# A change to a kernel

A Trainium2 kernel in raw Bass. Each change is traced through the code before it is run; then its result is given, and at the end why.

## The inputs

From the reference program:

~~~python
D_MODEL = 1024
BATCH = 1
SEQ = 256
DEPTH = 1
PLE_DIM = 256
MIX_WIDTH = D_MODEL
HG_WIDTH = D_MODEL // 2
HG_HEADS = 4
HG_DK = HG_WIDTH // HG_HEADS
HG_DV = HG_WIDTH // HG_HEADS
HG_CHUNK = 64
SB_WIDTH = MIX_WIDTH - HG_WIDTH
SB_HEADS = 8
SB_DH = SB_WIDTH // SB_HEADS
SB_BLOCK = 128
D_FF = -(-8 * D_MODEL // (3 * 256)) * 256
IN_COLS = 4 * HG_WIDTH + 3 * SB_WIDTH
EPS = 1e-6
D_MIX = D_MODEL
D_LRU = D_MIX // 2
LRU_HEADS = 8
LRU_HEAD_DIM = D_LRU // LRU_HEADS
CONV_WIDTH = 4
LRU_C = 8.0
D_GLA = D_MIX - D_LRU
GLA_HEADS = 4
GLA_DV = D_GLA // GLA_HEADS
GLA_DK = GLA_DV // 2
GLA_GATE_RANK = 16
GLA_GATE_NORM = 16.0
GLA_CHUNK = 64
N_GROUPS = 4
EXPERTS_PER_GROUP = 8
N_EXPERTS = N_GROUPS * EXPERTS_PER_GROUP
TOP_K = 2
D_EXPERT = D_MODEL // 2
MOE_BLOCK = 256
D_IN_PROJ = 2 * D_LRU + 2 * GLA_HEADS * GLA_DK + 2 * D_GLA + GLA_GATE_RANK
_drawn_inputs = setup_inputs
def setup_inputs(seed=0):
    out = dict(first_inputs(seed))
    for name, value in second_inputs(seed + 1).items():
        if name != "x":
            out[name + "_2"] = value
    return out
def setup_inputs(seed=0):
    import zlib
    import numpy as np
    out = dict(_drawn_inputs(seed))
    spreads = {}
    factors = {'conv_b_2': 3.393,
     'lru_br_2': 23.312,
     'lru_bi_2': 7.56,
     'gla_ba_2': 8.0,
     'b_coarse_2': 28.581,
     'b_fine_2': 8.0}
    for name, (base, spread) in spreads.items():
        noise = np.random.default_rng([zlib.crc32(name.encode()), seed]).standard_normal(out[name].shape)
        drawn = base * np.exp(spread * noise) if base else spread * noise
        out[name] = __import__('jax').numpy.asarray(drawn.astype(out[name].dtype))
    for name, factor in factors.items():
        out[name] = (out[name] * factor).astype(out[name].dtype)
    return out
~~~

## The kernel

This version passes the check below. Parts that the changes do not touch are left out, as marked.

~~~python
from contextlib import ExitStack
import concourse.bass as bass
from concourse import mybir
F32 = mybir.dt.float32
F32R = mybir.dt.float32r
I32 = mybir.dt.int32
U32 = mybir.dt.uint32
ALU = mybir.AluOpType
ACT = mybir.ActivationFunctionType
AX = mybir.AxisListType
P = 128
EPS = 1e-6
# ... lines 13 to 15 left out
def build_program(nc, d, out):
    T, D = d["x"].shape[1:]
    KT = D // P
# ... lines 19 to 35 left out
    NE, _, DE = d["w_gate_2"].shape[1:]
# ... lines 37 to 42 left out
    NBUF = 3
    NO = -(-NE // NBUF) * NBUF
    CH = 2048
    assert (T, D, DE, NE) == (256, 1024, 512, 32) and HW == 512
    ctx = ExitStack()
    with ctx:
# ... lines 49 to 52 left out
        for norm, sq_pairs, out_tiles in (
                ("n1", 0, 0), ("nhg", 2, 0), ("nsb", 2, 0), ("npost", 4, KT), ("nffn", 4, 0),
                ("nfpost", 2, 2), ("nmix2", 4, KT), ("nffn2", 4, KT)):
            for part in parts:
                shared[f"{norm}_{part}"] = (f"norm_{part}", parts[part])
                parts[part] += 1 if norm != "nfpost" else 0 if part == "ss" else TT
# ... lines 59 to 63 left out
        for layers in ((("proj1", IN1 // 512), ("proj2", IN2 // 512)),
                       (("wout1", D // 512), ("pgate", D // 512), ("wout2", D // 512))):
            group, rounds = layers[0][0], 0
            for layer, n in layers:
                for j in range(2):
                    shared[f"{layer}_full{j}"] = (f"{group}_slot{j}_full", 16 * rounds)
# ... lines 70 to 75 left out
        for layer, n in (("wout1", 6), ("ffn", KT), ("pgate", 4), ("proj2", KT), ("wout2", 4)):
            for part in ("hi", "lo"):
                shared[f"{layer}_src_{part}"] = (f"src_{part}", done)
            done += n
        FREE = {"act": ["proj1_out0", "proj1_out1", "wout1_out0", "wout1_out1"],
                "dve": ["hid_ready"],
                "pe": ["down_done", "tr_done", "gu_half", "gu_done", "yw_done"]}
# ... lines 83 to 87 left out
        for engine, steps in (
                ("act_a", (("gain_ready", 1), ("x_hi", 8), ("hT_ready", 4), ("vec_ready", 2), ("pT_ready", 1), ("lb_ready", 2),
                           ("csig_ready", 1), ("hg_sig", 4), ("vtok_ready", 4),
                           ("half_kept", 2 * (levels - 1)), ("a_ready", 8),
                           ("pp_out", 4))),
                ("act_b", (("lam", 3), ("glr_out", 1), ("ga", 5), ("ge_ready", 4),
                           ("lgate_out", 8), ("lru_a", 1), ("lru_th", 1), ("gv_out", 2),
                           ("lru_root", 1), ("gelu_tanh", 2), ("og_out", 2), ("og_sq", 2),
                           ("og_rms", 1), ("ec_ready", 1), ("h2tok", 4),
                           ("e21_ready", 1), ("xs_out", 8), ("last_root", 1), ("fin_ss", 2), ("fin_rms", 2),
                           ("fin_sc", 2))),
                ("dve_a", (("x_lo", 8), ("lbd_ready", 1), ("csil_ready", 1), ("crep_ready", 8), ("f_ready", 4),
                           ("q_ready", 1), ("k_ready", 4), ("hgate_ready", 4), ("z_out", 8),
                           ("sx_ready", 8), ("hg_mul", 2), ("mix_out", 4),
                           ("h1_ready", 4), ("ffn_col", 1), ("q_col", 3), ("y_tok", 1), ("h2_ready", 8),
                           ("h3_ready", 4))),
                ("dve_b", (("gs_ready", 1), ("lam_v", 3), ("conv0", 8), ("gs2_ready", 1), ("conv1", 8), ("ls_ready", 1),
                           ("b64_ready", 8), ("b256_ready", 2), ("la_ready", 4), ("gi_ready", 1),
                           ("a2_ready", 1), ("lru_m", 1), ("u_ready", 1), ("lru_h", 4),
                           ("gelu_y", 2), ("og_rinv", 1), ("og_part", 2),
# ... lines 108 to 114 stand in the diff
                          ("ohg_done", 2), ("osb_done", 2), ("mix_first", 1), ("npost_bc", 1), ("nffn_col", 1),
                          ("pp_first", 1), ("y_done", TT), ("pp_second", 1), ("yT_done", 4), ("pp_done", 2),
                          ("nmix2_bc", 1))),
                ("pe_b", (("glr_done", 1), ("ga_done", 1), ("lgate_done", 2), ("gl_done", 6),
                          ("gv_done", 2), ("og_done", 2), ("og_ss", 1), ("og_rows", 1),
                          ("crow_done", 1), ("lg_done", 1), ("rank_done", 1), ("gt2_rows", 1), ("xs_done", 8),
                          ("slot_rows", 1), ("comb_done", 1)))):
            done = 0
            for name, n in steps:
                shared[name] = (f"{engine}_steps", done)
                done += n
        sems = {}
        def sem(name):
            name, _ = shared.get(name, (name, 0))
            if name not in sems:
                sems[name] = ctx.enter_context(nc.semaphore(name))
            return sems[name]
# ... lines 132 to 163 left out
        ones = sb("ones", [P, T])
# ... lines 165 to 185 left out
        VO, at = {}, 0
# ... lines 187 to 192 left out
        bank = [ctx.enter_context(nc.psum_tensor(f"bank{i}", [P, 512], F32)) for i in range(4)]
# ... lines 194 to 210 left out
        def upto(name, value=1):
            _, before = shared.get(name, (name, 0))
            return sem(name), value + before
# ... lines 214 to 218 left out
        wout1 = ("wout1", d["w_out"][0], D // 256, (2, 3), (4, 5, 10, 12), None, SRC_LO)
        pgate = ("pgate", d["ple_gate"][0], D // 256, (2, 3), (6, 7, 8, 9), (2, 3), SRC_LO)
        proj2 = ("proj2", d["w_in_2"][0], IN2 // 256, (0, 1), (10, 4, 6, 7), (0, 1), SRC_HI)
        wout2 = ("wout2", d["w_out_2"][0], D // 256, (2, 3), (5, 8, 9, 11), (2, 3), SRC_LO)
# ... lines 223 to 225 left out
        def sp_load(sp, layer, i, j):
            name, w, _, sl = layer[:4]
            sp.dma_start(slot[sl[j]].rearrange("p (k n) -> p k n", k=KT),
                         w.rearrange("(k p) n -> p k n", p=P)[:, :, bass.ds(i * 512 + j * 256, 256)]
                         ).then_inc(sem(f"{name}_full{j}"), 16)
# ... lines 231 to 241 left out
        def sp_rest(sp, layer):
            name, n = layer[0], layer[2]
            with sp.Fori(1, n // 2) as i:
# ... lines 245 to 250 left out
        def act_hi(act, layer, i, j):
            name, sl, parts = layer[0], layer[3], layer[4]
            act.wait_ge(*upto(f"{name}_full{j}", i * 16 + 16))
            for h in range(2):
                c = slice(h * HALF, (h + 1) * HALF)
                act.activation(slot_r[parts[2 * j]][:, c], slot[sl[j]][:, c], ACT.Copy
                               ).then_inc(sem(f"{name}_hi{j}"), 1)
        def dve_lo(dve, layer, i, j):
            name, sl, parts = layer[0], layer[3], layer[4]
            for h in range(2):
                c = slice(h * HALF, (h + 1) * HALF)
# ... lines 262 to 271 left out
        def act_dense(act, layer, dst, func=ACT.Copy):
# ... lines 273 to 276 left out
            with act.Fori(1, n // 2) as i:
# ... lines 278 to 284 left out
        def dve_dense(dve, layer):
            with dve.Fori(1, layer[2] // 2) as i:
# ... lines 287 to 300 left out
        def pe_chunk(pe, b, parts, at, name, ready=None, between=None):
            w_hi, w_lo = slot_r[parts[0]], slot_r[parts[1]]
            x_hi, x_lo = (R24_r[:, a:a + KT * T] for a in at)
            def step(t, k, start):
                c = slice(k * 256 + t * P, k * 256 + (t + 1) * P)
# ... lines 306 to 324 left out
        def pe_dense(pe, layer, ready):
# ... lines 326 to 332 left out
            with pe.Fori(1, n // 2) as i:
# ... lines 334 to 352 left out
        def pe_norm(pe, name, n, squares, out):
            for k in range(n):
                if k % 2 == 0:
                    pe.wait_ge(*upto(f"{name}_sq", k // 2 + 1))
                mm = pe.matmul(out, ones[:, 0:P], tile(squares, k),
# ... lines 358 to 372 left out
        def pe_token_norm(pe, name, squares):
            for k in range(KT):
                if k % 2 == 0:
                    pe.wait_ge(*upto(f"{name}_sq", k // 2 + 1))
                for g in range(4):
                    mm = pe.matmul(token_ss(name)[g * 32:(g + 1) * 32, :], ones[:, 0:32],
# ... lines 379 to 393 left out
        def act_token_root(act, name, src):
            act.activation(token_rms(name), src, ACT.Sqrt, bias=epsc[:, :], scale=1.0 / D
# ... lines 396 to 411 left out
        n1_diag = mixin[:, D:D + T]
# ... lines 413 to 416 left out
        def gu_part(part, name, h):
            at = ("gate", "up").index(name) * 256
            return part[:, h * CH:(h + 1) * CH].rearrange("p (k n) -> p k n", n=512)[:, :, at:at + 256]
# ... lines 420 to 423 left out
        def y_part(t, h=0, n=2):
            return y_tok[:, t * D + h * 512:t * D + (h + n) * 512].rearrange("p (g n) -> p g n", g=n)
# ... lines 426 to 449 left out
        NL = NG + NE
        lg = vrow[:, 0:TT * NL]
        wg, cm = SV4[:, 0:KT * NL], SV4[:, 512:512 + KT * NL]
# ... lines 453 to 459 left out
        tbl = sb("tbl", [1, NV5 * NO + 1], I32)
        EID, START, COUNT, NW_AT, WB_AT = (i * NO for i in range(NV5))
# ... lines 462 to 473 left out
        table = bank[2][:, 256:256 + NV5 * NO + 1]
        y_out, scrap = mixin, Whi[:, 0:2 * D]
        def fin_acc(n, t):
            return acc[:, 2 * n:2 * n + 2, t * 256:(t + 1) * 256]
        def fin_half(region, t, n):
            return region[:, t * D + n * 512:t * D + (n + 1) * 512].rearrange("p (g n) -> p g n", g=2)
# ... lines 480 to 483 left out
        evals = pT[0:NE, 16:16 + NV5]
        ordkey = pT[0:NE, 24:25]
        perm = pT[0:NE, 32:32 + NO]
        permv = pT[0:NE, 72:72 + NV5 * NO + 1]
        gt2band = pT[:, 256:512]
        oh, yp_hi, yp_lo = (T4_r[:, i * 256:(i + 1) * 256] for i in range(3))
        slot_ix, past = SV4[:, 384:384 + NO * NWIN], SV4[:, 384 + NO * NWIN:384 + 2 * NO * NWIN]
        ix_now, wt_now = small[:, 60:61], small[:, 61:62]
        slot_diag = [S4[:, 512 + n * P:512 + (n + 1) * P] for n in range(4)]
        slot_diag += [SX2[:, n * P:(n + 1) * P] for n in range(4)]
        gt2_diag = G4
        xw = S4[:, 0:KT * WIN]
        sil, hid = V4[2 * WIN:P, 0:256], V4[2 * WIN:P, 256:512]
        hidw = V4[:, 256:512]
        hidT, yb = SV4[:, 0:P], SV4[:, P:P + 256]
        WSZ = KT * DE
# ... lines 500 to 505 stand in the diff
        NC1 = 3 * len(LEVELS) + 4
        tot = {1: T4[:, :]}
        for n, L in enumerate(LEVELS[1:]):
            tot[L] = rms[:, 1024 - 1024 // 2 ** n:1024 - 1024 // 2 ** (n + 1)]
        def level_q(li):
            return qd[li % 3]
        def level_k(li):
            return kd[li % 3] if li else tile(projR, 4, 4)
        def blocks(ap, L):
            return ap.rearrange("p (n l) -> p n l", l=2 * L)
        def mod_row(b):
            return slot[9][:, (b - 1) * 512:b * 512] if b else mixin[:, 0:512]
        def further_windows(e, windows, window):
            with e.If(windows > 1):
                with e.Fori(0, NWIN, 4) as a:
                    with e.If(windows > a + 1):
                        with e.Fori(0, 4, 2) as b:
                            with e.If(windows > a + b + 1):
                                with e.Fori(1, 3) as c:
# ... lines 525 to 528 left out
        def gu_bank(w):
            return bank[0 if w is not None else 1]
# ... lines 531 to 535 left out
        def load_next(e, now, seen, i, par, windows):
            following = e.value_load(tbl[0:1, bass.ds(i * NBUF + (NW_AT + par + 1), 1)],
# ... lines 538 to 545 left out
        ADA_B = 6 * D // CH
# ... lines 547 to 563 left out
        def _(sp):
# ... lines 565 to 658 left out
                sp.dma_start(mx[(n % 2) * 64:(n % 2) * 64 + 64, (n // 2) * KT:(n // 2 + 1) * KT],
                             row.rearrange("a (p k) -> a p k", k=KT)).then_inc(sem("mx_in"), 16)
            for n in range(2):
                sp.dma_start(mx[:, (2 + n) * KT:(3 + n) * KT],
                             d["b_ada_2"][0:1, (3 + n) * D:(4 + n) * D].rearrange("a (p k) -> (a p) k", k=KT)
                             ).then_inc(sem("mx_in"), 16)
            sp.dma_start(mx[:, 4 * KT:5 * KT], d["g_ffn_2"][0:1, :].rearrange("a (p k) -> (a p) k", k=KT)
                         ).then_inc(sem("mx_in"), 16)
            for c in range(4, len(PROJ2_ORDER)):
                proj2_load(sp, c)
            for j in range(2):
                sp.wait_ge(*upto(f"proj2_lo{j}", IN2_FULL // 512 * 2))
            wv = wcf[:, 0:KT * NL].rearrange("p (k n) -> p k n", k=KT)
            sp.dma_start(wv[:, :, 0:NG], d["w_coarse_2"][0].rearrange("(k p) n -> p k n", p=P)
                          ).then_inc(sem("rw_in"), 16)
            sp.dma_start(wv[:, :, NG:NL], d["w_fine_2"][0].rearrange("(k p) n -> p k n", p=P)
                          ).then_inc(sem("rw_in"), 16)
# ... lines 676 to 716 stand in the diff
                    number = sp.value_load(tbl[0:1, bass.ds(i * NBUF + (EID + par), 1)],
# ... lines 718 to 733 stand in the diff
                sp.dma_start(out[0][t * P:(t + 1) * P, :], y_out[:, t * D:(t + 1) * D]
                             ).then_inc(sem("stored"), 16)
            sp.wait_ge(*upto("stored", 16 * TT))
        @block.gpsimd
        def _(pool):
            pool.memset(ones[:, :], 1.0).then_inc(sem("ones_set"), 1)
            pool.memset(ident[:, :], 0.0).then_inc(sem("c0"), 1)
            pool.memset(ntri_ge[:, :], -1.0).then_inc(sem("c0"), 1)
            pool.memset(tri_lt[:, :], 1.0).then_inc(sem("c0"), 1)
            pool.memset(epsc[:, :], EPS).then_inc(sem("c0"), 1)
            pool.memset(nones[:, :], -1.0).then_inc(sem("c0"), 1)
            pool.memset(bigm[:, :], 0.0).then_inc(sem("c0"), 1)
            pool.memset(lmask[:, :, :], 0.0).then_inc(sem("c0"), 1)
            pool.wait_ge(*upto("c0", 7))
            pool.affine_select(out=ident[:, :], in_=ident[:, :], compare_op=ALU.not_equal, fill=1.0,
                               base=0, pattern=[[-1, P]], channel_multiplier=1
# ... lines 750 to 818 left out
            pool.memset(kept[0:NBUF, :], 1.0).then_inc(sem("moe_const"), 1)
# ... lines 820 to 844 left out
            for dst, per_tile in ((wg, gs[:, KT:2 * KT]), (cm, modT[:, 3 * KT:4 * KT])):
# ... lines 846 to 860 left out
            def expert(i, par):
                windows = pool.value_load(tbl[0:1, bass.ds(i * NBUF + (NW_AT + par), 1)],
                                          min_val=0, max_val=NWIN)
                with pool.If(windows > 0):
                    start = pool.value_load(tbl[0:1, bass.ds(i * NBUF + (START + par), 1)],
                                            min_val=0, max_val=SLOTS)
                    before = pool.value_load(tbl[0:1, bass.ds(i * NBUF + (WB_AT + par), 1)],
                                             min_val=0, max_val=MAXWIN)
                    def gather(w, first=False):
                        at = nc.s_assert_within(
                            start + w * WIN, 0, SLOTS,
                            skip_runtime_bounds_check_because="32 w < count, start + count <= slots")
                        if first:
                            pool.wait_ge(*upto("xs_out", KT))
                        for n, (k0, k1) in enumerate(((0, 5), (5, KT))):
                            pool.wait_ge(*upto("gu_done" if n else "gu_half", before + w))
                            pool.tensor_copy(xw[:, k0 * WIN:k1 * WIN].rearrange("p (k s) -> p k s", s=WIN),
                                             xs_view[n][:, :, bass.ds(at, WIN)]).then_inc(sem("xw"), 1)
                    gather(0, True)
                    further_windows(pool, windows, gather)
                    if par < NBUF - 1:
                        expert(i, par + 1)
            with pool.Fori(0, NO // NBUF) as i:
                expert(i, 0)
        @block.scalar
        def _(act):
# ... lines 887 to 896 left out
            def token_square(t):
                act.activation(mixin[:, 0:D], x_tok[:, t * D:(t + 1) * D], ACT.Square,
                               accum_out=n1_ms[:, t:t + 1]).then_inc(sem("n1_sq"), 1)
            token_square(0)
            for g in range(2):
                if g:
# ... lines 903 to 905 left out
                    act.activation(n1_col, n1_ms, ACT.Sqrt, bias=epsc[:, :], scale=1.0 / D
# ... lines 907 to 964 left out
            def soft(n):
                step, part = n // 2, slice(n % 2 * 1536, n % 2 * 1536 + 1536)
                if step == 0:
                    act.wait_ge(*upto("z_out", 4 * n + 4))
                    act.activation(lb_[:, part], zb[:, part], ACT.Abs).then_inc(sem("sp"), 1)
                    if n == 1:
                        act.activation(lru[:, 0:HT], lam, ACT.Abs).then_inc(sem("lam"), 1)
                else:
                    act.wait_ge(*upto("sp", n - 1))
                    if step == 1:
                        act.activation(lb_[:, part], lb_[:, part], ACT.Exp, scale=-1.0
                                       ).then_inc(sem("sp"), 1)
# ... lines 977 to 980 left out
                    else:
                        act.activation(lb_[:, part], lb_[:, part], ACT.Ln, bias=1.0
                                       ).then_inc(sem("sp"), 1)
# ... lines 984 to 1033 left out
            def gate_up_hi(i, h):
                for name in ("gate", "up"):
                    act.wait_ge(*upto(f"{name}_full", i * 16 + 16))
# ... lines 1037 to 1086 left out
            with act.Fori(1, NF - 1) as i:
# ... lines 1088 to 1095 left out
            def y_root(t):
                act.wait_ge(*upto("y_done", t + 1))
                act.activation(uT[:, t * D:(t + 1) * D].rearrange("p (g n) -> p g n", g=2), y_banks(t),
                               ACT.Square, accum_out=y_ss[:, t:t + 1]).then_inc(sem("nfpost_sq"), 1)
                act.wait_ge(*upto("nfpost_sq", t + 1))
                act.activation(y_f[:, t:t + 1], y_ss[:, t:t + 1], ACT.Sqrt, bias=q_col[:, t:t + 1],
                               scale=1.0 / D).then_inc(sem("nfpost_rms"), 1)
# ... lines 1103 to 1249 left out
            act.activation(rs[:, 18:18 + TT], bank[0][:, 64:64 + TT], ACT.Sqrt, bias=epsc[:, :],
                           scale=1.0 / D).then_inc(sem("nffn2_rms"), 1)
            act.wait_ge(*upto("cs_ready"))
            act.activation(rt[:, 0:TT * NG], rt[:, 0:TT * NG], ACT.Exp).then_inc(sem("ec_ready"), 1)
            for g in range(2):
                act.wait_ge(*upto("xtok_done", 2 * g + 2))
                for t in range(TT):
                    c = slice(t * D + g * 512, t * D + (g + 1) * 512)
# ... lines 1258 to 1277 left out
            def expert(i, par):
                windows = act.snap(act_now, min_val=0, max_val=NWIN)
                with act.If(windows > 0):
                    before = act.snap(act_seen, min_val=0, max_val=MAXWIN)
                    def gate(w):
                        act.wait_ge(*upto("gu_done", before + (1 if w is None else w + 1)))
                        if w is not None:
                            act.wait_ge(*upto("hid", before + w))
                        act.activation(sil, gu_bank(w)[0:2 * WIN, 0:256], ACT.Silu
                                       ).then_inc(sem("sil"), 1)
                    def down_part(now):
                        act.wait_ge(*upto("ht_done", now))
                        act.activation(
                            hidT.rearrange("p (c s) -> p c s", c=2),
                            bank[2][:, 0:T].rearrange("p (c s) -> p c s", c=2)
                            [:, :, 2 * WIN:P], ACT.Copy).then_inc(sem("ht_out"), 1)
                        act.wait_ge(*upto("y_scaled", now))
                        act.activation(yp_hi, yb, ACT.Copy).then_inc(sem("yp_hi"), 1)
                    gate(None)
                    load_next(act, act_now, act_seen, i, par, windows)
                    def further(w):
                        gate(w)
                        down_part(before + w)
                    further_windows(act, windows, further)
                    down_part(before + windows)
                    if par < NBUF - 1:
                        expert(i, par + 1)
            with act.Fori(0, NO // NBUF) as i:
                expert(i, 0)
# ... lines 1307 to 1313 left out
            act.wait_ge(*upto("fin_bias"))
            for t in range(TT):
                act.activation(rs[:, 22 + t:23 + t], rs[:, 20 + t:21 + t], ACT.Sqrt,
                               bias=rs[:, 28 + t:29 + t], scale=1.0 / D).then_inc(sem("fin_rms"), 1)
            act.wait_ge(*upto("fin_rinv"))
            act.wait_ge(*upto("fin_mul", 2 * TT))
            for t in range(TT):
                c = slice(t * D + 512, (t + 1) * D)
# ... lines 1322 to 1324 left out
        def _(pe):
            signal_free(pe, "pe")
            pe.wait_ge(*upto("ones_set"))
            def unread(n):
                for _ in range(n):
                    pe.matmul(bank[7][:, 0:T], ones[:, 0:P], ones[:, :], start=True, stop=True)
# ... lines 1331 to 1335 left out
            for b in range(4):
                for k in range(2):
                    for t in range(TT):
                        mm = pe.transpose(bank[XT_BANKS[b]][:, k * T + t * P:k * T + (t + 1) * P],
                                          x_tok[:, t * D + (2 * b + k) * P:t * D + (2 * b + k + 1) * P],
# ... lines 1341 to 1365 left out
            pe.matmul(bank[7][:, 0:T], ones[:, 0:P], n1_diag, start=True, stop=True).then_inc(sem("n1_ss"), 1)
# ... lines 1367 to 1382 left out
            with pe.Fori(1, 5) as r:
# ... lines 1384 to 1401 left out
            for h in range(SB_HEADS):
                if h >= 4:
                    pe.wait_ge(*upto("z_out", h - 3))
                r = slice((h % 2) * 64, (h % 2) * 64 + 64)
# ... lines 1406 to 1477 left out
            def wout1_chunk(i, j, first=False):
# ... lines 1479 to 1482 left out
                for part in range(2):
                    for t in range(2):
                        for k in range(part * HT, (part + 1) * HT):
                            if first and t == 0:
                                pe.wait_ge(*upto("wout1_src_lo", k // 2 + 1 if k < HT else k - 1))
                            c = slice(k * 256 + t * P, k * 256 + (t + 1) * P)
                            o = bank[WOUT1_BANKS[j][part]][:, t * T:(t + 1) * T]
# ... lines 1490 to 1493 left out
                    if part == 0 and i == 1 and j == 1:
# ... lines 1495 to 1502 left out
            def spare(b, n):
                for _ in range(n):
# ... lines 1505 to 1513 left out
            def gate_up(i, banks, free=None, ready=None, between=None):
                for h in range(2):
                    pe.wait_ge(*upto("gate_lo", i * 2 + (h + 1)))
                    pe.wait_ge(*upto("up_lo", i * 2 + (h + 1)))
                    if h == 0 and free is not None:
# ... lines 1519 to 1521 left out
                    for k in range(4 * h, 4 * h + 4):
                        if ready:
                            ready(k)
                        w_hi, w_lo = (part[:, k * 512:(k + 1) * 512] for part in (GU_HI, GU_LO))
# ... lines 1526 to 1542 left out
            def down(i, parts=(10, 11), first=False, last=False):
# ... lines 1544 to 1546 left out
                def products(t, k):
                    x_hi, x_lo = (T4_r[:, a + k * T + t * P:a + k * T + (t + 1) * P] for a in (0, 512))
                    for h in range(2):
                        o = acc[:, 2 * t + h, :]
                        c = slice(k * D + h * 512, k * D + (h + 1) * 512)
# ... lines 1552 to 1575 left out
            with pe.Fori(1, NF - 1) as i:
# ... lines 1577 to 1579 left out
            def pp(b):
                for m in range(2):
                    for k in range(PLE // P):
                        mm = pe.matmul(bank[PP_BANKS[b]][:, m * T:(m + 1) * T],
                                       slot[5][:, k * D + (2 * b + m) * P:k * D + (2 * b + m + 1) * P],
# ... lines 1585 to 1591 left out
            def y_transposes(t):
                for k in range(KT):
                    at = (k % 2) * T + t * P
                    mm = pe.transpose(bank[YT_BANKS[k // 2]][:, at:at + P],
                                      y_tok[:, t * D + k * P:t * D + (k + 1) * P], ident[:, :])
# ... lines 1597 to 1618 left out
            for b in range(1, ADA_B):
                pe.wait_ge(*upto(f"pgate_out{b - 1}", 2))
                for j in range(4):
                    mm = pe.matmul(bank[ADA_BANK[b]][32 * j:32 * j + 32, :], ones[:, 0:32],
# ... lines 1623 to 1658 left out
            def gla_scores(n, L):
# ... lines 1660 to 1662 left out
                for h in range(GLA_HEADS):
                    r = slice((h % 2) * 64, (h % 2) * 64 + 64)
# ... lines 1665 to 1702 left out
            for h in range(GLA_HEADS):
                if h % 2 == 0:
                    pe.wait_ge(*upto("og_sq", h // 2 + 1))
                mm = pe.matmul(bank[6][h * 32:(h + 1) * 32, T:2 * T], ones[:, 0:32],
# ... lines 1707 to 1715 left out
            def wout2_half(j, ks):
                w_hi, w_lo = (slot_r[n] for n in wout2[4][2 * j:2 * j + 2])
                for t in range(2):
                    for k in ks:
                        if t == 0:
                            pe.wait_ge(*upto("wout2_src_lo", k // 2 + 1))
                        c = slice(k * 256 + t * P, k * 256 + (t + 1) * P)
# ... lines 1723 to 1737 left out
            pe.matmul(bank[1][:, 64:64 + NL], ones[:, 0:P], cm_sum, start=True, stop=False)
            pe.matmul(bank[1][:, 64:64 + NL], ones[0:1, 0:P], bcf[:, :], start=False, stop=True
                      ).then_inc(sem("crow_done"), 1)
            def logits(b):
                pe.wait_ge(*upto("x2_ready", 2 * b + 2))
                for k in range(2 * b, 2 * b + 2):
                    for t in range(TT):
                        mm = pe.matmul(bank[t][:, 0:NL], half(hT, k, t), wg[:, k * NL:(k + 1) * NL],
# ... lines 1746 to 1766 left out
            for t in range(TT):
                mm = pe.matmul(bank[0][:, 64 + t:65 + t], half(xk, 0, t), ones[:, 0:1],
# ... lines 1769 to 1774 left out
            pe.matmul(bank[1][0:NE, 3 * NE:3 * NE + 1], A0, ones[:, 0:1], start=True, stop=False)
            pe.matmul(bank[1][0:NE, 3 * NE:3 * NE + 1], A1, ones[:, 0:1], start=False, stop=True)
            pe.matmul(bank[1][:, 0:NE], tri_lt[:, :], A0, start=True, stop=True)
            pe.matmul(bank[1][:, NE:2 * NE], ones[:, 0:P], A0, start=True, stop=False)
            pe.matmul(bank[1][:, NE:2 * NE], tri_lt[:, :], A1, start=False, stop=True)
            pe.matmul(bank[1][:, 2 * NE:3 * NE], ones[:, 0:P], A0, start=True, stop=False)
            pe.matmul(bank[1][:, 2 * NE:3 * NE], ones[:, 0:P], A1, start=False, stop=True
# ... lines 1782 to 1784 left out
            for k in range(KT):
                mm = pe.matmul(bank[2][(k // 2) * WIN:(k // 2 + 1) * WIN, (k % 2) * P:(k % 2 + 1) * P],
                               ones[:, 0:WIN], gt2_diag[:, k * P:(k + 1) * P], start=True, stop=True)
# ... lines 1788 to 1791 left out
            def gather(k, t):
                c = slice(t * D + k, (t + 1) * D, KT)
# ... lines 1794 to 1801 left out
            for k in range(KT):
# ... lines 1803 to 1806 left out
                if k == 6:
                    pe.wait_ge(*upto("perm_set", 2))
                    pe.matmul(table, ones[0:NE, 0:P], permv, start=True, stop=True
# ... lines 1810 to 1816 left out
            pe.wait_ge(*upto("tbl_ready"))
            pe.wait_ge(*upto("slot_ix"))
            pe.wait_ge(*upto("xs_out", 6))
            for n in range(4 * TT):
                mm = pe.matmul(bank[2 + n // 4][:, (n % 4) * P:(n % 4 + 1) * P], ones[:, 0:P],
                               slot_diag[n], start=True, stop=True)
            mm.then_inc(sem("slot_rows"), 1)
            def combine(last=None):
                for part in (yp_hi, yp_lo):
                    if last is not None:
                        pe.wait_ge(*upto("yp_hi" if part is yp_hi else "yp_lo", last))
                    for t in range(TT):
                        for g in range(P // WIN):
                            band = slice(g * WIN, (g + 1) * WIN)
                            mm = pe.matmul(bank[4 + g][:, t * 256:(t + 1) * 256],
                                           oh[band, t * P:(t + 1) * P], part[band, :], start=False,
                                           stop=last is not None and t == TT - 1 and part is yp_lo,
# ... lines 1834 to 1847 stand in the diff
                        for k in range(KT):
# ... lines 1849 to 1856 stand in the diff
                                               xw[:, k * WIN:(k + 1) * WIN],
                                               (gate, up)[g // 2][:, c:c + 256],
                                               start=(k == 0), stop=(k == KT - 1))
                        mm.then_inc(sem("gu_done"), 1)
                    def down_part(now, last=False):
                        pe.wait_ge(*upto("slot_rows_out", 2))
                        pe.wait_ge(*upto("hid", now))
                        for c in range(2):
                            mm = pe.transpose(bank[2][:, c * P:(c + 1) * P], hidw[:, c:2 * P:2],
                                              ident[:, :])
                        mm.then_inc(sem("ht_done"), 1)
                        pe.wait_ge(*upto("yp_lo", now - 1))
# ... lines 1869 to 1876 stand in the diff
                                    bank[3][g * WIN:(g + 1) * WIN, 0:T], hidT[:, at:at + WIN],
                                    down[:, f * D + g * 256:f * D + (g + 1) * 256],
                                    start=(f == 0), stop=(f == DE // P - 1))
                        mm.then_inc(sem("yw_done"), 1)
                        if last:
                            load_next(pe, pe_now, pe_seen, i, par, windows)
                    gate_up(None)
                    def further(w):
                        gate_up(w)
                        down_part(before + w)
                        pe.wait_ge(*upto("hid", before + w + 1))
# ... lines 1888 to 1896 stand in the diff
        def _(dve):
            signal_free(dve, "dve")
            dve.wait_ge(*upto("gain_ready"))
            for g in range(2):
                for k in range(4 * g, 4 * g + 4):
                    dve.wait_ge(*upto("x_hi", k // 2 * 2 + 2))
                    dve.scalar_tensor_tensor(
                        out=tile(R24_r[:, KT * T:2 * KT * T], k),
                        in0=bank[XT_BANKS[k // 2]][:, (k % 2) * T:(k % 2 + 1) * T],
                        scalar=v("attn_pre_norm", k), in1=tile(R24_r, k).bitcast(F32),
                        op0=ALU.mult, op1=ALU.subtract).then_inc(sem("x_lo"), 1)
                c = slice(g * HALF, (g + 1) * HALF)
                dve.wait_ge(*upto("proj1_hi0", g + 1))
                dve.tensor_tensor(slot_r[proj1[4][1]][:, c], slot[proj1[3][0]][:, c],
                                  slot_r[proj1[4][0]][:, c].bitcast(F32), ALU.subtract
                                  ).then_inc(sem("proj1_lo0"), 1)
            dve_lo(dve, proj1, 0, 1)
# ... lines 1914 to 1941 left out
            for k in range(KT):
                dve.tensor_scalar(crep[:, k * 32:(k + 1) * 32], ones[:, 0:32], csil[:, k:k + 1], None,
# ... lines 1944 to 2032 left out
            def softplus(n):
                c = slice(n * 768, (n + 1) * 768)
                dve.scalar_tensor_tensor(out=lb_[:, c], in0=zb[:, c], scalar=0.0, in1=lb_[:, c],
                                         op0=ALU.max, op1=ALU.add).then_inc(sem("lm_ready"), 1)
            def stick(h):
                c = slice(h * 384, (h + 1) * 384)
# ... lines 2039 to 2299 left out
            for c in range(8):
                dve.tensor_tensor_scan(b64[:, c * 64:(c + 1) * 64], ones[:, 0:64],
                                       ls[:, c * 64:(c + 1) * 64], 0.0, ALU.mult, ALU.add
                                       ).then_inc(sem("b64_ready"), 1)
            for k in range(GLA_QT):
                dve.tensor_tensor_scan(b256[:, k * T:(k + 1) * T], ones[:, 0:T],
# ... lines 2306 to 2508 left out
            def h2_low(g):
                dve.wait_ge(*upto("h2tok", 2 * g + 2))
                for t in range(TT):
                    c = slice(t * D + g * 512, t * D + (g + 1) * 512)
# ... lines 2513 to 2519 left out
            step(dve.tensor_tensor_scan(base[:, 1:NE + 1], ones[:, 0:NE], bank[1][:, 2 * NE:3 * NE], 0.0,
# ... lines 2521 to 2567 left out
            step(dve.tensor_scalar(perm, iot[0:NE, 0:NO], 1000.0, ordkey, ALU.subtract, ALU.is_equal))
            dve.wait_ge(*upto("evals_set", 3))
            dve.tensor_copy(permv[:, NV5 * NO:NV5 * NO + 1], counts3[:, 2:3]).then_inc(sem("perm_set"), 1)
            dve.tensor_tensor(permv[:, 0:NV5 * NO].rearrange("p (v o) -> p v o", o=NO),
                              perm.unsqueeze(1).to_broadcast([NE, NV5, NO]),
                              evals.unsqueeze(2).to_broadcast([NE, NV5, NO]), ALU.mult
                              ).then_inc(sem("perm_set"), 1)
            dve.wait_ge(*upto("table_done"))
            dve.tensor_copy(tbl[:, :], table[0:1, :]).then_inc(sem("tbl_ready"), 1)
            def by_rank(at):
                return table[:, at:at + NO].unsqueeze(2).to_broadcast([P, NO, NWIN])
            inside = within.unsqueeze(1).to_broadcast([P, NO, NWIN])
            scratch = V4[:, 512:1024]
            row = scratch[:, 0:NO * NWIN]
# ... lines 2582 to 2597 left out
            def expert(i, par):
                windows = dve.snap(dve_now, min_val=0, max_val=NWIN)
                with dve.If(windows > 0):
                    before = dve.snap(dve_seen, min_val=0, max_val=MAXWIN)
                    def hidden(w):
                        now = before + (1 if w is None else w + 1)
                        dve.wait_ge(*upto("sil", now))
                        if w is not None:
# ... lines 2606 to 2608 left out
                    def places(w, now):
                        dve.tensor_copy(ix_now, slot_ix[:, bass.ds(i * NBUF * NWIN + par * NWIN + w, 1)]
# ... lines 2611 to 2623 left out
                    def scaled(now):
                        dve.wait_ge(*upto("wt_now", now))
                        dve.wait_ge(*upto("oh", now))
                        dve.wait_ge(*upto("yw_done", now))
# ... lines 2628 to 2642 left out
                    load_next(dve, dve_now, dve_seen, i, par, windows)
                    scaled(before + windows)
                    if par < NBUF - 1:
                        expert(i, par + 1)
            with dve.Fori(0, NO // NBUF) as i:
                expert(i, 0)
            dve.wait_ge(*upto("comb_done"))
            last = scrap[:, 3 * 512:4 * 512]
            dve.tensor_copy(last, acc[:, 3, :]).then_inc(sem("fin_copy"), 1)
            dve.wait_ge(*upto("fin_copy"))
            for t in range(TT):
                c = slice(t * 256, (t + 1) * 256)
                dve.scalar_tensor_tensor(out=fin_half(y_out, t, 1)[:, 0, :], in0=last[:, c], scalar=1.0,
                                         in1=last[:, c], op0=ALU.mult, op1=ALU.mult,
                                         accum_out=rs[:, 28 + t:29 + t]).then_inc(sem("fin_sq"), 1)
            dve.wait_ge(*upto("fin_sq", TT))
            dve.tensor_scalar(rs[:, 28:28 + TT], rs[:, 28:28 + TT], 1.0 / D, EPS, ALU.mult, ALU.add
                              ).then_inc(sem("fin_bias"), 1)
            dve.wait_ge(*upto("gfin_in", 16))
            for t in range(TT):
                dve.tensor_tensor(fin_half(y_out, t, 1)[:, 1, :], last[:, t * 256:(t + 1) * 256],
                                  fin_half(gfin, 0, 1)[:, 1, :], ALU.mult).then_inc(sem("fin_mul"), 1)
            dve.wait_ge(*upto("fin_ss", TT))
            for t in range(TT):
                dve.tensor_tensor(fin_half(y_out, t, 1)[:, 0, :], acc[:, 2, t * 256:(t + 1) * 256],
                                  fin_half(gfin, 0, 1)[:, 0, :], ALU.mult).then_inc(sem("fin_mul"), 1)
            dve.wait_ge(*upto("fin_rms", TT))
            dve.reciprocal(rs[:, 22:22 + TT], rs[:, 22:22 + TT]).then_inc(sem("fin_rinv"), 1)
            dve.wait_ge(*upto("fin_rinv"))
            for t in range(TT):
                dve.scalar_tensor_tensor(out=fin_half(y_out, t, 0), in0=fin_acc(0, t), scalar=rs[:, 22 + t:23 + t],
                                         in1=fin_half(gfin, 0, 0), op0=ALU.mult, op1=ALU.mult
                                         ).then_inc(sem("y_ready"), 1)
# ... lines 2676 to 2697 left out
~~~

## The check

Each version is built for the chip and then run in the instruction-level simulator with its race detector on. The run must end, and the outputs must be finite and agree with the reference within bounds. A version can fail by a data race, a semaphore race, a deadlock, NaN or inf, wrong values, a read of memory that it has not written, or a refusal by the build. The simulator fills memory that was never written with NaN and refuses most reads of bytes that still belong to an earlier tile.

## Change 1, to the kernel above

~~~diff
--- before.py
+++ after.py
@@ -108,7 +108,8 @@
                            ("mx_ready", 3), ("base_zero", 1), ("cm_sum", 1), ("x2_ready", 8), ("lg_out", 2),
                            ("cs_ready", 1), ("a_set", 1), ("dm_ready", 1), ("counts_in", 1),
                            ("psel_ready", 2), ("counts_set", 3), ("evals_set", 3),
-                           ("perm_set", 2), ("fin_copy", 1), ("fin_sq", 2), ("fin_bias", 1), ("fin_mul", 4))),
+                           ("perm_set", 2), ("fin_copy", 1), ("fin_sq", 2), ("fin_bias", 1), ("fin_mul", 4),
+                           ("fin_rinv", 1), ("y_ready", 2))),
                 ("pool_a", (("lv_zero", 1),)),
                 ("pe_a", (("gT_done", 1), ("xT_done", 4), ("vT_done", 1), ("pT_done", 1), ("vtok_done", 4), ("z_done", 8),
                           ("lv_done", levels + 1), ("sx_done", 8),
@@ -500,6 +501,7 @@
         Wx = [[w[:, i * WSZ:(i + 1) * WSZ] for i in range(3)] for w in (Whi, Wlo)]
         Wx += [[w3_gate[:, :], projR[:, 3072:3072 + WSZ], R24[:, 0:WSZ]]]
         MAXWIN = NE + SLOTS // WIN
+        WHOLE = (2, 8)
         qd = [sq[:, 0:1024], sq[:, 1024:2048], uT[:, 0:1024]]
         kd = [xk[:, 0:1024], xk[:, 1024:2048], uT[:, 1024:2048]]
         ALL_LEVELS = LEVELS + [P]
@@ -676,41 +678,48 @@
             sp.dma_start(bcf[:, 0:NG], d["b_coarse_2"]).then_inc(sem("rw_in"), 16)
             sp.dma_start(bcf[:, NG:NL], d["b_fine_2"]).then_inc(sem("rw_in"), 16)
             sp_rest(sp, wout2)
-            def expert_part(name, e, par, halves=(0, 1)):
+            def expert_part(name, e, par, piece, full):
                 at, w = {"wg": (0, "w_gate_2"), "wu": (1, "w_up_2"), "wd": (2, "w_down_2")}[name]
                 w = d[w][0][bass.ds(e, 1)]
-                for h in halves:
-                    if name == "wd":
-                        rows = w.rearrange("a (h p c) n -> p (a h) (c n)", h=2, c=2)[:, h:h + 1, :]
-                        place, full = Wx[par][at][:, h * 2 * D:(h + 1) * 2 * D], f"wd_full{par}_{h}"
-                    else:
-                        c = slice(h * 5 * DE, (5, KT)[h] * DE)
-                        rows = w.rearrange("a (p k) n -> p a (k n)", p=P)[:, :, c]
-                        place, full = Wx[par][at][:, c], f"gu_full{par}_{h}"
-                    sp.dma_start(place.rearrange("p (a n) -> p a n", a=1), rows).then_inc(sem(full), 16)
+                place = Wx[par][at]
+                if name == "wd":
+                    rows, n = w.rearrange("a (h p c) n -> p (a h) (c n)", h=2, c=2), 2
+                    if piece is not None:
+                        rows, n = rows[:, piece:piece + 1, :], 1
+                        place = place[:, piece * 2 * D:(piece + 1) * 2 * D]
+                else:
+                    rows, n = w.rearrange("a (p k) n -> p a (k n)", p=P), 1
+                    if piece is not None:
+                        c = slice(piece * 5 * DE, (5, KT)[piece] * DE)
+                        rows, place = rows[:, :, c], place[:, c]
+                sp.dma_start(place.rearrange("p (a n) -> p a n", a=n), rows
+                             ).then_inc(sem(f"{full}_full{par}"), 16)
+            def expert_pieces(name, e, par, pieces=(0, 1)):
+                for h in pieces:
+                    expert_part(name, e, par, h, ("wd", "gu")[name != "wd"] + str(h))
             for j in range(2):
                 sp.wait_ge(*upto(f"proj2_done{j}", IN2_FULL // 512))
-            expert_part("wg", 0, 0)
-            expert_part("wg", 1, 1)
+            expert_pieces("wg", 0, 0)
+            expert_pieces("wg", 1, 1)
             sp.wait_ge(*upto("mix2_ready", 3))
-            expert_part("wu", 2, 2)
+            expert_pieces("wu", 2, 2)
             for j in range(2):
                 sp.wait_ge(*upto(f"wout2_done{j}", 2))
-            expert_part("wu", 0, 0)
-            expert_part("wd", 0, 0)
+            expert_pieces("wu", 0, 0)
+            expert_pieces("wd", 0, 0)
             sp.wait_ge(*upto("pp_done", 2))
-            expert_part("wu", 1, 1)
-            expert_part("wd", 1, 1)
+            expert_pieces("wu", 1, 1)
+            expert_pieces("wd", 1, 1)
             sp.wait_ge(*upto("og_rows"))
             sp.dma_start(gfin[:, :], d["g_final_2"].partition_broadcast(P)
                          ).then_inc(sem("gfin_in"), 16)
             sp.wait_ge(*upto("nffn2_ss"))
             sp.wait_ge(*upto("xtok_done", 4))
-            expert_part("wg", 2, 2)
+            expert_pieces("wg", 2, 2)
             sp.wait_ge(*upto("xs_done", KT))
-            expert_part("wd", 2, 2)
+            expert_pieces("wd", 2, 2)
             sp.wait_ge(*upto("tbl_ready"))
-            def expert(i, par):
+            def expert(i, par, part):
                 windows = sp.value_load(tbl[0:1, bass.ds(i * NBUF + (NW_AT + par), 1)],
                                         min_val=0, max_val=NWIN)
                 with sp.If(windows > 0):
@@ -718,16 +727,32 @@
                                            min_val=0, max_val=NE - 1)
                     used = sp.value_load(tbl[0:1, bass.ds(i * NBUF + (WB_AT + par - NBUF + 1), 1)],
                                          min_val=0, max_val=MAXWIN)
-                    for h in range(2):
-                        sp.wait_ge(*upto("gu_done" if h else "gu_half", used))
-                        expert_part("wg", number, par, (h,))
-                        expert_part("wu", number, par, (h,))
+                    if part == 0:
+                        for h in range(2):
+                            sp.wait_ge(*upto("gu_done" if h else "gu_half", used))
+                            expert_pieces("wg", number, par, (h,))
+                            expert_pieces("wu", number, par, (h,))
+                    else:
+                        sp.wait_ge(*upto("gu_done", used))
+                        expert_part("wg", number, par, None, "gu0")
+                        if part == 1:
+                            expert_part("wu", number, par, None, "gu1")
+                        else:
+                            expert_part("wu", number, par, 0, "gu1")
+                            expert_part("wu", number, par, 1, "gu2")
                     sp.wait_ge(*upto("yw_done", used))
-                    expert_part("wd", number, par)
+                    if part == 1:
+                        expert_part("wd", number, par, None, "wd0")
+                    else:
+                        expert_pieces("wd", number, par)
                     if par < NBUF - 1:
-                        expert(i, par + 1)
-            with sp.Fori(1, NO // NBUF) as i:
-                expert(i, 0)
+                        expert(i, par + 1, part)
+            with sp.Fori(1, WHOLE[0]) as i:
+                expert(i, 0, 0)
+            with sp.Fori(*WHOLE) as i:
+                expert(i, 0, 1)
+            with sp.Fori(WHOLE[1], NO // NBUF) as i:
+                expert(i, 0, 2)
             for t in range(TT):
                 sp.wait_ge(*upto("y_ready", t + 1))
                 sp.wait_ge(*upto("fin_sc", t + 1))
@@ -1834,14 +1859,27 @@
                                            skip_group_check=True)
                 return mm
             pe_now, pe_seen = expert_registers(pe)
-            def expert(i, par):
+            def expert(i, par, part):
                 gate, up, down = Wx[par]
+                def gu_full(h):
+                    at = i * 32 + 32 if part == 0 else i * 16 + 16 * (WHOLE[0] + 1)
+                    if h == 2:
+                        at = i * 16 - 16 * (WHOLE[1] - 1)
+                    return sem(f"gu{h}_full{par}"), at
+                def wd_full(h):
+                    return sem(f"wd{h}_full{par}"), i * 16 + 16 - 16 * (WHOLE[1] - WHOLE[0]) * (h and part == 2)
                 windows = pe.snap(pe_now, min_val=0, max_val=NWIN)
                 with pe.If(windows > 0):
                     before = pe.snap(pe_seen, min_val=0, max_val=MAXWIN)
                     def gate_up(w):
                         if w is None:
-                            pe.wait_ge(*upto(f"gu_full{par}_0", i * 32 + 32))
+                            pe.wait_ge(*gu_full(0))
+                            if part == 2:
+                                for _ in range(8):
+                                    pe.matmul(bank[2][:, T:2 * T], ones[:, 0:P], ones[:, :],
+                                              start=True, stop=True)
+                            if part:
+                                pe.wait_ge(*gu_full(1))
                             pe.wait_ge(*upto("xw", before * 2 + 1))
                         else:
                             pe.wait_ge(*upto("xw", (before + w) * 2 + 1))
@@ -1849,8 +1887,8 @@
                             if k == 5:
                                 mm.then_inc(sem("gu_half"), 1)
                                 pe.wait_ge(*upto("xw", (before + (1 if w is None else w + 1)) * 2))
-                                if w is None:
-                                    pe.wait_ge(*upto(f"gu_full{par}_1", i * 32 + 32))
+                                if w is None and part != 1:
+                                    pe.wait_ge(*gu_full(2 if part else 1))
                             for g in range(4):
                                 c = k * DE + (g % 2) * 256
                                 mm = pe.matmul(gu_bank(w)[g * WIN:(g + 1) * WIN, 0:256],
@@ -1869,8 +1907,8 @@
                         combine().then_inc(sem("comb"), 1)
                         pe.wait_ge(*upto("ht_out", now))
                         for f in range(DE // P):
-                            if f % 2 == 0:
-                                pe.wait_ge(*upto(f"wd_full{par}_{f // 2}", i * 16 + 16))
+                            if f == 0 or f == 2 and part != 1:
+                                pe.wait_ge(*wd_full(f // 2))
                             at = (f % 2) * 2 * WIN + (f // 2) * WIN
                             for g in range(4):
                                 mm = pe.matmul(
@@ -1888,9 +1926,13 @@
                     further_windows(pe, windows, further)
                     down_part(before + windows, True)
                     if par < NBUF - 1:
-                        expert(i, par + 1)
-            with pe.Fori(0, NO // NBUF) as i:
-                expert(i, 0)
+                        expert(i, par + 1, part)
+            with pe.Fori(0, WHOLE[0]) as i:
+                expert(i, 0, 0)
+            with pe.Fori(*WHOLE) as i:
+                expert(i, 0, 1)
+            with pe.Fori(WHOLE[1], NO // NBUF) as i:
+                expert(i, 0, 2)
             total = pe.snap(pe_seen, min_val=1, max_val=MAXWIN)
             combine(total).then_inc(sem("comb_done"), 1)
         @block.vector
~~~

### Trace

1. The diff, hunk by hunk.
 - Table `dve_b`: `fin_rinv` (1) and `y_ready` (2) join semaphore `dve_b_steps` after `fin_mul`.
 - `WHOLE = (2, 8)` is added.
 - SP `expert_part` gains `piece` and `full`. `expert_pieces` wraps it, with names `gu0/gu1/gu2_full{par}` and `wd0/wd1_full{par}` in place of `gu_full{par}_h` and `wd_full{par}_h`.
 - SP loop: split into i=1 (part 0), i=2..7 (part 1) and i=8..10 (part 2), since NO=33 and NO//NBUF=11.
 - PE `gate_up`: new wait targets, and eight matmuls into `bank[2][:, T:2*T]` in part 2.
 - PE `down_part`: the second `wd` wait is dropped in part 1.
 - PE loop: split into 0..1, 2..7 and 8..10.

2. The merge into `dve_b_steps`. DVE issues `fin_mul` twice, twice more, then the reciprocal with `fin_rinv`, then waits on it, then issues two `y_ready` increments. That is the table's order: 4, 1, 2, with TT=2. No earlier base changes, because the new entries are last. Could ACT's `upto("fin_mul", 2 * TT)` after `fin_rinv` now mean something else? Its target lies one below the `fin_rinv` target, so it is already met. SP's `upto("y_ready", t + 1)` becomes base+1 and base+2, reached only by the two `y_ready` instructions. All increments come from DVE, whose queue the Trainium skill gives as strict FIFO, and the DVE's own wait on `fin_rinv` sits between. Closed.

3. The names. `("wd","gu")[name != "wd"] + str(h)` gives `gu0` for `wg` and `wu`, and `wd0` for `wd`. None of these is a key printed in `shared`. The prologue leaves gu0=32, gu1=32, wd0=16 and wd1=16 for each par.

4. Semaphore number. Before: 3×(2+2)=12. After: 3×(3+2)=15. Two names moved into `dve_b_steps`, so the net is plus one. The skill gives 256 per NeuronCore. The full count needs lines left out, so only this small growth is on record.

5. Counts on `gu0`. SP at i=1 adds 32, giving 64; PE part 0 waits for `i * 32 + 32` = 32, then 64. Part 1 adds 16 for the whole `wg`: i=2 gives 80, and PE asks for 16·2+48=80; i=7 gives 160, asked 112+48=160. Part 2: i=8 gives 176, asked 128+48; i=10 gives 208, asked 208. Agreed.

6. `gu1` follows the same numbers: whole `wu` in part 1 (+16), piece 0 of `wu` in part 2 (+16). `gu2` starts at i=8: 16 supplied, asked 128−112=16; i=10: 48 supplied, asked 160−112=48. Agreed.

7. `wd0`: +16 every trip, asked 16i+16. `wd1`: 32 after i=1, nothing in part 1, 48 at i=8. PE asks for 16·8+16−16·6=48, and at i=10 for 176−96=80, where SP has reached 80. For h=0 the factor `(h and part == 2)` is 0, and for h=1 in part 0 it is False. Agreed.

8. Is every byte covered before it is read? In part 1, k=0..7 reads gate and up after `gu_full(0)` and `gu_full(1)`, both whole tensors. In part 2, gate is whole under gu0, up columns 0..5·DE are under gu1, and the rest under gu2, which is waited at k==5 by `if w is None and part != 1`. In part 0, gu0 covers both first pieces and gu1 both second pieces. Part 1 `down` waits for `wd0` at f==0, a whole transfer. Part 2 waits at f==0 and f==2. Closed.

9. Overwrite of a slot. SP in parts 1 and 2 waits `gu_done >= used`, and no longer `gu_half`. `used` comes from index i·3+par−2 of the windows-before table: all windows up to the expert three back, the slot's last occupant. The skill says matmuls complete in program order, so `gu_done` also covers k<5. `wd` is still behind `yw_done >= used`. Closed.

10. Can two different transfers meet one wait? In part 1 the next `gu0` increment for that par comes only after `gu_done` of the occupant, whose PE wait came earlier. At the seam i=1 to i=2, PE's wait for gu1=64 at k==5 also precedes its `gu_done`. For `wd1`, the 32 wait precedes `yw_done` of i=1, long before i=8. In part 0 gu0 still needs both its transfers, the full 32. The skill's warning about in-flight DMAs sharing a semaphore does not bite, since the full total is awaited.

11. Transfer shapes. Whole `wd`: source `[1,512,1024]` with h=2, c=2 becomes [128, 2, 2048]; place [128, 4096] with a=2 becomes [128, 2, 2048], and half h lands at h·2048 = h·2·D, as the pieces do. Whole `wg`/`wu`: source [128, 1, 4096], place [128, 1, 4096]. For par 2 the place is `w3_gate[:, :]`, whose declaration is left out; its pieces already end at KT·DE = 4096 and it stands beside slices of WSZ=4096. The descriptor count is small, far below 65,535. No cast or transpose is introduced.

12. The eight new matmuls. Operands `ones[:, 0:P]` and `ones[:, :]` are [128,128] and [128,256] F32, output [128,256] F32 within one bank, the form `unread` uses. Does anything live in bank 2, columns 256:512? `table` lay there, and the slot rows n=2,3 also. The slot rows are read before `slot_rows_out` reaches 2, and PE waited for that in `down_part` of earlier experts; experts nest under `windows > 0`, and `pe_now` runs on through the loops.

13. Could ACT be reading bank 2 when they run? ACT's `hidT` copy reads `bank[2][:, 0:T]` and increments `ht_out`. PE's previous `down_part` has `pe.wait_ge(*upto("ht_out", now))` before its down products, so that read is complete. DVE's `scaled` follows `yw_done`, made in bank 3; its reading lines are left out. `gu_bank(None)` is bank 1, which the stubs do not touch, and the open accumulation in banks 4 to 7 keeps its written bits, since `start=True` clears bank 2 only. The later transposes refill bank 2 columns 0:T in PE order. Closed.

14. Deadlock. SP loading expert n+3 waits only for work of expert n. PE on n needs loads issued earlier. The prologue loads experts in slots 0..2 unconditionally, as i=0 on PE expects. The one-trip `Fori(1, 2)` already occurs in `sp_rest` with n=4. PE carries `pe_now` and `pe_seen` across the loop seams: at i=1, par 2, `load_next` reads entry 6, which is i=2, par 0. No cycle appears.

15. Weighing. No fault is met on the printed lines. The riskiest new access is the part 2 write to bank 2, closed by `pe.wait_ge(*upto("ht_out", now))`. The residual risks are the semaphore total, which grows by one, and the unprinted width of `w3_gate`. The forecast is that the version passes.

Verdict before the run: it passes the check (chance of passing: 88 in 100).

### Result

The version passed the check. It also gave the right result on a Trainium2 chip.

## Why change 1 passed

A near version failed with a semaphore race:

~~~text
SemaphoreRace: PE (I-6462) waits for semaphore $138 gu_full0_0 >= 176, which can be met by SP (I-742) (incremented it to 176) and also by SP (I-743) (incremented it to 192): on hardware the wait may pass after either.
~~~

From that version to this one (the hunks that bear on the fault; 2 others are left out):

~~~diff
--- before.py
+++ after.py
@@ -678,37 +679,36 @@
             sp.dma_start(bcf[:, NG:NL], d["b_fine_2"]).then_inc(sem("rw_in"), 16)
             sp_rest(sp, wout2)
-            def expert_part(name, e, par, halves=(0, 1)):
+            def expert_part(name, e, par, piece, full):
                 at, w = {"wg": (0, "w_gate_2"), "wu": (1, "w_up_2"), "wd": (2, "w_down_2")}[name]
                 w = d[w][0][bass.ds(e, 1)]
-                if halves is None:
-                    if name == "wd":
-                        rows, dims = w.rearrange("a (h p c) n -> p (a h) (c n)", h=2, c=2), dict(a=2)
-                    else:
-                        rows, dims = w.rearrange("a (p k) n -> p a (k n)", p=P), dict(a=1)
-                    full = {"wg": "gu_full%d_0", "wu": "gu_full%d_1", "wd": "wd_full%d_0"}[name] % par
-                    sp.dma_start(Wx[par][at].rearrange("p (a n) -> p a n", **dims), rows
-                                 ).then_inc(sem(full), 16)
-                for h in halves or ():
-                    if name == "wd":
-                        rows = w.rearrange("a (h p c) n -> p (a h) (c n)", h=2, c=2)[:, h:h + 1, :]
-                        place, full = Wx[par][at][:, h * 2 * D:(h + 1) * 2 * D], f"wd_full{par}_{h}"
-                    else:
-                        c = slice(h * 5 * DE, (5, KT)[h] * DE)
-                        rows = w.rearrange("a (p k) n -> p a (k n)", p=P)[:, :, c]
-                        place, full = Wx[par][at][:, c], f"gu_full{par}_{h}"
-                    sp.dma_start(place.rearrange("p (a n) -> p a n", a=1), rows).then_inc(sem(full), 16)
+                place = Wx[par][at]
+                if name == "wd":
+                    rows, n = w.rearrange("a (h p c) n -> p (a h) (c n)", h=2, c=2), 2
+                    if piece is not None:
+                        rows, n = rows[:, piece:piece + 1, :], 1
+                        place = place[:, piece * 2 * D:(piece + 1) * 2 * D]
+                else:
+                    rows, n = w.rearrange("a (p k) n -> p a (k n)", p=P), 1
+                    if piece is not None:
+                        c = slice(piece * 5 * DE, (5, KT)[piece] * DE)
+                        rows, place = rows[:, :, c], place[:, c]
+                sp.dma_start(place.rearrange("p (a n) -> p a n", a=n), rows
+                             ).then_inc(sem(f"{full}_full{par}"), 16)
+            def expert_pieces(name, e, par, pieces=(0, 1)):
+                for h in pieces:
+                    expert_part(name, e, par, h, ("wd", "gu")[name != "wd"] + str(h))
             for j in range(2):
                 sp.wait_ge(*upto(f"proj2_done{j}", IN2_FULL // 512))
-            expert_part("wg", 0, 0)
-            expert_part("wg", 1, 1)
+            expert_pieces("wg", 0, 0)
+            expert_pieces("wg", 1, 1)
             sp.wait_ge(*upto("mix2_ready", 3))
-            expert_part("wu", 2, 2)
+            expert_pieces("wu", 2, 2)
             for j in range(2):
                 sp.wait_ge(*upto(f"wout2_done{j}", 2))
-            expert_part("wu", 0, 0)
-            expert_part("wd", 0, 0)
+            expert_pieces("wu", 0, 0)
+            expert_pieces("wd", 0, 0)
             sp.wait_ge(*upto("pp_done", 2))
-            expert_part("wu", 1, 1)
-            expert_part("wd", 1, 1)
+            expert_pieces("wu", 1, 1)
+            expert_pieces("wd", 1, 1)
             sp.wait_ge(*upto("og_rows"))
             sp.dma_start(gfin[:, :], d["g_final_2"].partition_broadcast(P)
@@ -728,25 +728,30 @@
                     used = sp.value_load(tbl[0:1, bass.ds(i * NBUF + (WB_AT + par - NBUF + 1), 1)],
                                          min_val=0, max_val=MAXWIN)
-                    if whole:
-                        sp.wait_ge(*upto("gu_done", used))
-                        expert_part("wg", number, par, None)
-                        expert_part("wu", number, par, None)
-                        sp.wait_ge(*upto("yw_done", used))
-                        expert_part("wd", number, par, None)
-                    else:
+                    if part == 0:
                         for h in range(2):
                             sp.wait_ge(*upto("gu_done" if h else "gu_half", used))
-                            expert_part("wg", number, par, (h,))
-                            expert_part("wu", number, par, (h,))
-                        sp.wait_ge(*upto("yw_done", used))
-                        expert_part("wd", number, par)
+                            expert_pieces("wg", number, par, (h,))
+                            expert_pieces("wu", number, par, (h,))
+                    else:
+                        sp.wait_ge(*upto("gu_done", used))
+                        expert_part("wg", number, par, None, "gu0")
+                        if part == 1:
+                            expert_part("wu", number, par, None, "gu1")
+                        else:
+                            expert_part("wu", number, par, 0, "gu1")
+                            expert_part("wu", number, par, 1, "gu2")
+                    sp.wait_ge(*upto("yw_done", used))
+                    if part == 1:
+                        expert_part("wd", number, par, None, "wd0")
+                    else:
+                        expert_pieces("wd", number, par)
                     if par < NBUF - 1:
-                        expert(i, par + 1, whole)
+                        expert(i, par + 1, part)
             with sp.Fori(1, WHOLE[0]) as i:
-                expert(i, 0)
+                expert(i, 0, 0)
             with sp.Fori(*WHOLE) as i:
-                expert(i, 0, True)
+                expert(i, 0, 1)
             with sp.Fori(WHOLE[1], NO // NBUF) as i:
-                expert(i, 0)
+                expert(i, 0, 2)
             for t in range(TT):
                 sp.wait_ge(*upto("y_ready", t + 1))
@@ -1858,10 +1863,10 @@
                 gate, up, down = Wx[par]
                 def gu_full(h):
-                    at = (i * 32 + 32, i * 16 + 16 * (WHOLE[0] + 1),
-                          i * 32 + (32 - 16 * (WHOLE[1] - WHOLE[0])))[part]
-                    return sem(f"gu_full{par}_{h}"), at
+                    at = i * 32 + 32 if part == 0 else i * 16 + 16 * (WHOLE[0] + 1)
+                    if h == 2:
+                        at = i * 16 - 16 * (WHOLE[1] - 1)
+                    return sem(f"gu{h}_full{par}"), at
                 def wd_full(h):
-                    at = i * 16 + (16 - 16 * h * (WHOLE[1] - WHOLE[0]) * (part == 2))
-                    return sem(f"wd_full{par}_{h}"), at
+                    return sem(f"wd{h}_full{par}"), i * 16 + 16 - 16 * (WHOLE[1] - WHOLE[0]) * (h and part == 2)
                 windows = pe.snap(pe_now, min_val=0, max_val=NWIN)
                 with pe.If(windows > 0):
@@ -1869,12 +1874,10 @@
                     def gate_up(w):
                         if w is None:
+                            pe.wait_ge(*gu_full(0))
                             if part == 2:
-                                landed, both = gu_full(0)
-                                pe.wait_ge(landed, both - 16)
-                                for _ in range(5):
+                                for _ in range(8):
                                     pe.matmul(bank[2][:, T:2 * T], ones[:, 0:P], ones[:, :],
                                               start=True, stop=True)
-                            pe.wait_ge(*gu_full(0))
-                            if part == 1:
+                            if part:
                                 pe.wait_ge(*gu_full(1))
                             pe.wait_ge(*upto("xw", before * 2 + 1))
@@ -1886,5 +1889,5 @@
                                 pe.wait_ge(*upto("xw", (before + (1 if w is None else w + 1)) * 2))
                                 if w is None and part != 1:
-                                    pe.wait_ge(*gu_full(1))
+                                    pe.wait_ge(*gu_full(2 if part else 1))
                             for g in range(4):
                                 c = k * DE + (g % 2) * 256
~~~

The weak place is part 2, where PE starts eight unread matmuls into `bank[2][:, T:2 * T]` once one of the expert's transfers has landed. Here that is `pe.wait_ge(*gu_full(0))`. It holds because SP gives `gu0` a single transfer per trip, `expert_part("wg", number, par, None, "gu0")`. With par 0 at i=8, `gu0` goes from 160 to 176 and PE asks for 8·16+48=176. The two `wu` pieces use `gu1` (asked 176) and `gu2` (asked 16).

The near version counted both first pieces, `wg` and `wu`, on `gu_full0_0`: 160, then 176, then 192. Its `pe.wait_ge(landed, both - 16)` asked for 192−16=176, the value in the message. SP (I-742) and SP (I-743) are likely the `wg` and `wu` pieces at i=8. DMA completion is not FIFO by the Trainium skill, so the half count does not say which landed. The deciding rule comes from the message: a wait below the total of increments in flight can be met by either when neither increment is ordered after the other.

The near version then waited for the full 192 before reading weights, so a harmful result on a chip is unlikely; not run.

In part 0, sharing `gu0` is protected by asking for the full `i * 32 + 32`. The next refill waits for `gu_half` or `gu_done`.

The trace in hindsight. The forecast was right. Steps 5 to 8 decided it: the recounted totals agree, gu0 at 176 and 208, gu2 at 16 and 48, wd1 at 48 and 80. Step 10 stops short: it argues for part 1, the seam and part 0, but not for the part 2 wait on `gu0`, which is the spot where the near version raced. Step 5's single +16 per trip supplies the reason. Step 15 ranked the bank 2 write as riskiest instead. Step 4 (semaphore total), step 11 (width of `w3_gate`) and step 13 (DVE's reading lines) rested on left-out lines. The pass settles that the build accepts the first two, and the simulator reported no conflict on bank 2.

To carry over. When a wait is added for one of several DMAs in flight on a shared semaphore, check whether its target is below their combined total. If it is, and an increment that the wait does not count is ordered neither after the wait nor after the increments it counts, give that transfer its own semaphore, ask for the combined total, or put that increment in such an order; with its own semaphore, every later target must be recounted across the loop seams.
